# A change to a kernel

A Trainium2 kernel in Tile. Each change is traced through the code before it is run; then its result is given, and at the end why.

## The inputs

From the reference program:

~~~python
D_MODEL = 1024
BATCH = 1
SEQ = 512
DEPTH = 1
CTX_LEN = 256
GRID_W = 64
D_MIX = D_MODEL
GLA_WIDTH = D_MIX // 2
GLA_HEADS = 4
GLA_DK = 64
GLA_DV = GLA_WIDTH // GLA_HEADS
GLA_QK = GLA_HEADS * GLA_DK
GLA_RANK = 16
GLA_GATE_NORM = 16.0
GLA_CHUNK = 64
S5_WIDTH = D_MIX - GLA_WIDTH
S5_CH = 16
S5_GROUPS = S5_WIDTH // S5_CH
S5_STATE = 64
N_EXPERTS = 32
TOP_K = 4
D_FF = D_MODEL
SWIGLU_ALPHA = 1.702
SWIGLU_LIMIT = 7.0
MOE_BLOCK = 128
EPS = 1e-6
IN_SPLITS = (GLA_QK, 2 * GLA_QK, 2 * GLA_QK + GLA_WIDTH, 2 * GLA_QK + 2 * GLA_WIDTH,
             2 * GLA_QK + 2 * GLA_WIDTH + 2 * GLA_RANK)
IN_COLS = IN_SPLITS[-1] + S5_WIDTH
kernel_name = "hybrid_gla_s5_moe_prefix_dit"
_first_inputs = setup_inputs
_narrow_inputs = setup_inputs
~~~

The reference program's inputs, by name, type and shape:

~~~text
x: float32 [1, 512, 1024]
c: float32 [1, 1024]
ctx: float32 [1, 256, 1024]
c_ctx: float32 [1024]
ada_w: float32 [1, 1024, 6144]
ada_b: float32 [1, 6144]
norm_mix_w: float32 [1, 1024]
w_in: float32 [1, 1024, 2080]
gla_lr_up: float32 [1, 2, 16, 256]
gla_lr_bias: float32 [1, 2, 256]
gla_norm_w: float32 [1, 128]
s5_lam_re: float32 [1, 2, 32, 64]
s5_lam_im: float32 [1, 2, 32, 64]
s5_log_dt: float32 [1, 2, 32]
s5_b_re: float32 [1, 2, 32, 64, 16]
s5_b_im: float32 [1, 2, 32, 64, 16]
s5_c_re: float32 [1, 2, 32, 16, 64]
s5_c_im: float32 [1, 2, 32, 16, 64]
s5_d: float32 [1, 512]
glu_w: float32 [1, 512, 512]
glu_b: float32 [1, 512]
w_out: float32 [1, 1024, 1024]
norm_ffn_w: float32 [1, 1024]
router_w: float32 [1, 1024, 32]
router_b: float32 [1, 32]
exp_w_gu: float32 [1, 32, 1024, 2048]
exp_b_gu: float32 [1, 32, 2048]
exp_w_down: float32 [1, 32, 1024, 1024]
exp_b_down: float32 [1, 32, 1024]
final_norm_w: float32 [1024]
~~~

## The kernel

This version passes the check below. Parts that the changes do not touch are left out, as marked.

~~~python
import math
from contextlib import ExitStack
import numpy as np
import concourse.bass as bass
import concourse.tile as tile
from concourse import mybir
from concourse._compat import with_exitstack
F32 = mybir.dt.float32
F32R = mybir.dt.float32r
BF = mybir.dt.bfloat16
I32 = mybir.dt.int32
I16 = mybir.dt.int16
U32 = mybir.dt.uint32
AF = mybir.ActivationFunctionType
OP = mybir.AluOpType
AX = mybir.AxisListType
PSUM = bass.MemoryType.PSUM
D = 1024
L = 512
LC = 256
P = 128
KT = D // P
EPS = 1e-6
PI = math.pi
C1 = 6.28125
C2 = 0.0019350051879882812
C3 = 2 * PI - C1 - C2
MAGIC = 1.5 * 2.0 ** 23
PLACES = 13
ORDER = (12, 2, 6, 0, 1, 4, 7, 5, 3, 9, 8, 10, 11)
NSLOT2 = 2
# ... lines 32 to 42 stand in the diff
def hybrid_layer_kernel(ctx, tc, I, out, tap=None, stage=99):
    nc = tc.nc
    if tap is None:
        tap = lambda *a: None
    keep_ = ctx.enter_context(tc.tile_pool(name="keep", bufs=1))
    S = ctx.enter_context(tc.tile_pool(name="slots", bufs=1))
    dram = ctx.enter_context(tc.tile_pool(name="dram", bufs=1, space=bass.MemoryType.DRAM))
    H = ctx.enter_context(tc.tile_pool(name="halves", bufs=1))
    pro = ExitStack()
    psum = pro.enter_context(tc.tile_pool(name="psum", bufs=1, space=PSUM))
    consts = pro.enter_context(tc.tile_pool(name="consts", bufs=1))
    W = pro.enter_context(tc.tile_pool(name="whalves", bufs=1))
    small = pro.enter_context(tc.tile_pool(name="small", bufs=2))
    V = nc.vector
    def place(n, name, shape=(P, 2048), dt=F32):
        return S.tile(list(shape), dt, name=name, tag=f"n{n}")
    def half(n, name, shape=(P, 1024), dt=F32):
        return H.tile(list(shape), dt, name=name, tag=f"h{n}")
    def whalf(name, shape=(P, 1024), dt=F32, n=None):
        if n is None:
            return W.tile(list(shape), dt, name=name, tag="w", bufs=HALVES["w"])
        return W.tile(list(shape), dt, name=name, tag=f"w{n}")
    def work(name, shape=(P, 512), dt=F32):
        return small.tile(list(shape), dt, name=name, tag="t2k", bufs=4)
    def bank(name):
        return psum.tile([P, 512], F32, name=name, tag="b", bufs=6)
    sides_ = [0]
    def side(name, n=None):
        if n is None:
            sides_[0] ^= 1
            n = sides_[0]
        return psum.tile([P, 512], F32, name=name, tag=f"c{n}")
    ident = keep_.tile([P, P], F32, name="ident")
# ... lines 76 to 82 left out
    V.tensor_reduce(eye16, ident.rearrange("p (g c) -> p c g", c=16), AX.X, OP.add)
    restart = consts.tile([P, 512], F32, name="restart")
    nc.gpsimd.memset(restart, 1.0)
    nc.gpsimd.memset(restart.rearrange("p (c t) -> p c t", t=P)[:, :, 0:1], 0.0)
    keep = consts.tile([P, 2, P], I32, name="keep")
    for z in range(2):
        V.tensor_scalar(keep[:, z], io, 0.0, None, OP.is_gt if z == 0 else OP.is_lt)
    def transpose(ps, src, k=P):
        nc.tensor.transpose(ps, src, ident[:k, :k])
# ... lines 92 to 103 stand in the diff
    nc.scalar.dma_start(rows[32:40], I["norm_mix_w"].rearrange("o (r p) -> (o r) p", p=P))
    lamr = consts.tile([64, 64], F32, name="lamr")
# ... lines 106 to 129 stand in the diff
    xc = [xcs[:, 4 * j:4 * j + 4] for j in range(2)]
    win = I["w_in"][0].rearrange("(k p) n -> p k n", p=P)
    def load(name, src):
        ws = []
        for j in range(src.shape[1] // 2):
            w = whalf(f"{name}_w{j}", (P, 2, 512))
            nc.sync.dma_start(w, src[:, 2 * j:2 * j + 2])
            ws.append(w)
# ... lines 138 to 204 stand in the diff
            def col(c0):
# ... lines 206 to 270 stand in the diff
        eng.tensor_tensor(tmp, a[1], b[1], op=OP.mult)
        eng.tensor_tensor(o[0], o[0], tmp, op=OP.subtract)
# ... lines 273 to 285 stand in the diff
            transpose(pb[:, c * 32:(c + 1) * 32], bv[:, c], 32)
# ... lines 287 to 294 stand in the diff
            a = a[:, :, ::-1]
        if channel_first:
            return a.rearrange("p g (o k) -> p g o k", o=1).to_broadcast([P, n, 16, 8])
        return a.rearrange("p g (k o) -> p g k o", o=1).to_broadcast([P, n, 8, 16])
    def over_powers(m, d, channel_first, g0=0, n=16):
        a = m[:, d * 16 + g0:d * 16 + g0 + n]
        if channel_first:
            return a.rearrange("p g (c o) -> p g c o", o=1).to_broadcast([P, n, 16, 8])
        return a.rearrange("p g (o c) -> p g o c", o=1).to_broadcast([P, n, 8, 16])
    wt = {}
    def chunk_weights(d):
        pr_, pi_ = powers(0, d, d == 1, 0, True), powers(1, d, d == 1, 0, True)
# ... lines 307 to 312 stand in the diff
                t = work("wtmp", (P, 4, 16, 8))
# ... lines 314 to 337 stand in the diff
        for j in range(2):
            cl.append([place(3 + 4 * j + r, f"cl{j}{r}", (P, 2, 8, 8, 16)) for r in range(2)])
            for d in range(2):
                g0 = j * 8
                c0, c1 = over_powers(cc_[0], d, False, g0, 8), over_powers(cc_[1], d, False, g0, 8)
                pr0, pi0 = powers(0, d, d == 0, 1, False, g0, 8), powers(1, d, d == 0, 1, False, g0, 8)
                for o, a, b, op in ((cl[j][0][:, d], pr0, pi0, (0, 1)), (cl[j][1][:, d], pr0, pi0, (1, 0))):
                    m0, m1 = ((c0, pr0), (c1, pi0)) if op[0] == 0 else ((c1, pr0), (c0, pi0))
                    for g in range(0, 8, 4):
                        gs = slice(g, g + 4)
                        cd = work("wtmp", (P, 4, 8, 16))
                        V.tensor_tensor(o[:, gs], m0[0][:, gs], m0[1][:, gs], op=OP.mult)
                        V.tensor_tensor(cd, m1[0][:, gs], m1[1][:, gs], op=OP.mult)
                        V.tensor_tensor(o[:, gs], o[:, gs], cd, op=OP.add if op[0] == 0 else OP.subtract)
    def lags():
        for j in range(2):
            lag = work("lag", (P, 2, 15, 16))
            pl = side("plag")
            for ti in range(2):
                def out_(q):
                    return pl[32 * q:32 * q + 32, ti * 240:(ti + 1) * 240], ti * 4 + q, j * 8 + ti * 4 + q
                for d in range(2):
                    for r in range(2):
                        for q in range(4):
                            o, gl_, gp = out_(q)
                            w8 = cl[j][r][:, d, gl_].rearrange("p k c -> p (k c)")
                            src = w8[:, 0:112] if d == 0 else w8[:, 16:128]
                            dst = o[:, 128:240] if d == 0 else o[:, 0:112]
                            nc.tensor.matmul(dst, bd[r][:, d * 16 + gp], src, start=(r == 0), stop=(r == 1),
                                             skip_group_check=True)
# ... lines 368 to 373 left out
            nc.scalar.activation(lag.rearrange("p t k c -> p (t k c)"), pl[:, :480], AF.Copy)
            for ti in range(2):
                t = j * 2 + ti
                V.scalar_tensor_tensor(lag[:, ti, 7], eye16, cols[:, 40 + t:41 + t], lag[:, ti, 7], op0=OP.mult, op1=OP.add)
            nc.sync.dma_start(ld[j * 256:(j + 1) * 256].rearrange("(t q) k -> q t k", q=P), lag.rearrange("p t k c -> p t (k c)"))
    def distances(j):
        TZ.append(place(9 + j, f"TZ{j}", (P, 16, P)))
        tz = TZ[j].rearrange("(c s) g n -> s c g n", s=8)
        for s_ in range(8):
# ... lines 383 to 432 stand in the diff
        return xcs[:, k, lo:lo + n]
    def unit(w, h, o, opens, lhs, rhs):
        for kk in range(2):
            k = 2 * h + kk
            nc.tensor.matmul(o, lhs(k, w[:, kk]), rhs(k, w[:, kk]), start=opens and k == 0, stop=k == KT - 1,
                             skip_group_check=True)
    def project(name, c0, outs, also=None):
        for h in range(4):
            w = wcols(name, c0, h)[0]
# ... lines 442 to 448 left out
        return wk
    pu = [bank(f"pu{t}") for t in range(4)]
    puc = [bank(f"puc{t}") for t in range(2)]
    outs = []
# ... lines 453 to 495 stand in the diff
    udc = dram.tile([512, LC], F32, name="udc")
    with tc.high_priority():
      for t in range(4):
        uT = work("uT")
# ... lines 500 to 510 stand in the diff
        nc.sync.dma_start(U[j][:, :, 64:96], udc[f].rearrange("(g c) (s w) -> (c s) g w", c=16, s=8))
    tap("U0", U[0])
    XV = keep_.tile([P, 16, 2, 2, 65], F32, name="XV", tag="xv")
    vt = []
    def chunk_inputs(h):
# ... lines 516 to 522 stand in the diff
                for r in range(2):
                    for g2 in range(2):
                        nc.tensor.matmul(pv[g2 * 64:(g2 + 1) * 64, (d * 2 + r) * 96:(d * 2 + r + 1) * 96],
                                         wt[d][r][:, gp, g2 * 64:(g2 + 1) * 64], U[g2][:, gp, :],
                                         start=True, stop=True)
            pvv = pv[:, :384].rearrange("p (d r w) -> p d r w", d=2, r=2)
            nc.scalar.activation(bass.AP(tensor=XV.tensor, offset=XV.offset + gp * 260 + 1,
                                         ap=[list(XV.ap[0]), [129, 2], [65, 2], [1, 64]]), pvv[..., 0:64], AF.Copy)
# ... lines 531 to 570 left out
    nc.scalar.activation(kc2, kc2, AF.Exp, scale=1.0 / 16)
    qd, kd = {}, {}
    sc = consts.tile([P, 2, 2, 4, 3], F32, name="sc")
    for z in range(2):
# ... lines 575 to 577 left out
        cv = cum.rearrange("p h (c t) -> p h c t", t=P)
        mid, last = (63, 127) if z == 0 else (64, 0)
# ... lines 580 to 588 left out
        nc.scalar.activation(kd[z], cum, AF.Exp, scale=-1.0 / 16)
    se = consts.tile([P, 2, 2, 4, 3], F32, name="se")
    nc.scalar.activation(se, sc, AF.Exp, scale=1.0 / 16)
    outs = []
    for t in range(4):
        outs.append((pk[t], True, colsl(t), lambda k, wk: hlat(k)))
        if t >= 2:
# ... lines 596 to 602 stand in the diff
        nc.scalar.activation(kT[:, t], pk[2 + t], AF.Copy)
    nc.scalar.activation(kcT.rearrange("p h t -> p (h t)"), pkc, AF.Copy)
    nc.sync.dma_start(gq[:, 0:2], qT)
    nc.sync.dma_start(gq[:, 2:4], kT)
    for z in range(2):
        V.tensor_tensor(kc2[:, z], kc2[:, z], kcT, op=OP.mult)
    for z in range(2):
        qdl = V.tensor_tensor(qd[z], qd[z], qT, op=OP.mult)
        kdl = V.tensor_tensor(kd[z], kd[z], kT, op=OP.mult)
    def pairs(n, d, g0, ng):
        w, m = 16 >> n, 1 << n
        cv = vt[d][:, g0:g0 + ng].rearrange("p g r (c b) -> p g r c b", b=2 * m)
# ... lines 615 to 617 left out
        V.tensor_tensor(ta, first, re, op=OP.mult)
        V.tensor_tensor(tb, first[:, :, ::-1], im, op=OP.mult)
        V.tensor_tensor(second, second, ta, op=OP.add)
        V.tensor_tensor(second, second, tb, op=OP.add)
# ... lines 622 to 633 left out
    def spread(d, g0, ng, first, step, swap=False):
# ... lines 635 to 643 left out
        V.tensor_tensor(ta, spread(d, 0, 16, src, step), re, op=OP.mult)
        V.tensor_tensor(tb, spread(d, 0, 16, src, step, True), im, op=OP.mult)
        V.tensor_tensor(to, to, ta, op=OP.add)
        return V.tensor_tensor(to, to, tb, op=OP.add)
# ... lines 648 to 653 left out
        src, dst = xv(n, 64 - n), xv(n + 8, 56 - n)
        sa = small.tile([P, 16, 2, 2], F32, name="sa")
        sb = small.tile([P, 16, 2, 2], F32, name="sb")
        V.tensor_tensor(sa, src, lr64, op=OP.mult)
        V.tensor_tensor(sb, src[:, :, :, ::-1], lx64, op=OP.mult)
        V.tensor_tensor(sa, sa, sb, op=OP.add)
        V.tensor_tensor(dst, sa, dst, op=OP.add)
# ... lines 661 to 668 left out
    outs = []
    for t in range(6):
        outs.append((pv[t], True, (lambda k, wk, t=t: hlat(k, t * P, P) if t < 4 else hctx(k, (t - 4) * P, P)), weights))
# ... lines 672 to 695 left out
        pb = bank("pkt")
# ... lines 697 to 739 left out
    bias = bias_parts(tc, dram, I, whalf, work)
# ... lines 741 to 790 left out
        sq_, rs = head_norm(ov)
# ... lines 792 to 836 left out
    ordered.enter_context(tc.manual_schedule(engines={mybir.EngineType.SP}))
# ... lines 838 to 882 left out
    R = route_constants(tc, mt, io, ident)
# ... lines 884 to 902 left out
        sq = work("sq2", (P, 512), BF)
# ... lines 904 to 906 left out
        pb = bank("pgl")
# ... lines 908 to 929 left out
        nc.scalar.activation(z_, pz, AF.Sigmoid, bias=cols[:, 48 + b:49 + b])
        V.tensor_tensor(s5T[:, b], z_, yg[:, b], op=OP.mult)
    ordered.close()
    h2d = dram.tile([L, D], F32, name="h2d")
    acc = dram.tile([L, D], F32, name="acc")
    for t in range(4):
        nc.sync.dma_start(x1[t], I["x"][0, t * P:(t + 1) * P])
    A2, B2 = half(4, "A2"), half(5, "B2")
    brow_(B2, 1)
    brow_(A2, 2)
# ... lines 940 to 949 stand in the diff
    lg = R["lg"]
    def marks_():
        return small.tile([P, NE, 4], F32, name="oh", bufs=1)
    nt = [{} for t in range(4)]
    def begun(t):
        nt[t]["m0"] = small.tile([P, 1], F32, name=f"m0{t}", bufs=1)
        V.tensor_scalar(nt[t]["m0"], ss2[t][:, 0:1], 1.0 / D, EPS, OP.mult, OP.add)
    def stat(t):
        ms, rt = [small.tile([P, 1], F32, name=name) for name in ("ms", "rt")]
# ... lines 959 to 961 left out
    def norm(t):
        ms, rt = nt[t]["root"]
        r0, e = [small.tile([P, 1], F32, name=name) for name in ("r0", "e")]
        V.reciprocal(r0, rt)
        V.scalar_tensor_tensor(e, r0, ms, r0, op0=OP.mult, op1=OP.mult)
        V.tensor_scalar(e, e, -0.5, 1.5, OP.mult, OP.add)
        nt[t]["rs"] = small.tile([P, 1], F32, name="rs")
        V.tensor_tensor(nt[t]["rs"], r0, e, op=OP.mult)
# ... lines 970 to 1000 left out
    ordered.enter_context(tc.manual_schedule(engines={getattr(mybir.EngineType, o) for o in ORD}))
# ... lines 1002 to 1057 left out
NE = 32
# ... lines 1059 to 1063 left out
def route_constants(tc, mt, io, ident):
    nc = tc.nc
    V = nc.vector
    at = [0]
# ... lines 1068 to 1082 left out
    R = {}
# ... lines 1084 to 1114 left out
    V.scalar_tensor_tensor(qcol, mul, float(L), qcol, op0=OP.mult, op1=OP.add)
# ... lines 1116 to 1145 left out
    V = tc.nc.vector
# ... lines 1147 to 1152 left out
    V.tensor_copy(R["mb"][:, t], R["mask"][:, t])
def places(tc, R, bank):
    nc = tc.nc
    V = nc.vector
    mb, mask, one, posm = [R[k] for k in ("mb", "mask", "one", "posm")]
# ... lines 1158 to 1171 left out
    V = nc.vector
# ... lines 1173 to 1177 left out
    V.tensor_tensor(e4, e4, es.to_broadcast([P, 4, 4]), op=OP.mult)
# ... lines 1179 to 1188 left out
def moe_phase(ctx, tc, I, out, place, half, dram, transpose, R, x1, h2d, acc, modd):
    nc = tc.nc
    V = nc.vector
    psum = ctx.enter_context(tc.tile_pool(name="psm", bufs=1, space=PSUM))
    def bank(tag, bufs=1):
        return psum.tile([P, 512], F32, name=tag, tag=tag, bufs=bufs)
    rest = bank("rest")
    mc = ctx.enter_context(tc.tile_pool(name="mc", bufs=1))
    cnt, cnti, posm, tv, iot, pid, ie = [R[k] for k in ("cnt", "cnti", "posm", "tv", "iot", "pid", "ie")]
    qcol, emod, mul, bparts, eqe, uno, tok = [R[k] for k in ("qcol", "emod", "mul", "bparts", "eqe", "uno", "tok")]
    mw = ctx.enter_context(tc.tile_pool(name="mw", bufs=2))
    S2 = ctx.enter_context(tc.tile_pool(name="slots2", bufs=NSLOT2))
    turns = [0]
    def ring(name, shape=(P, 2048), dt=F32, at=None):
# ... lines 1203 to 1208 left out
        return S2.tile(list(shape), dt, name=name, tag="s")
# ... lines 1210 to 1250 left out
    def table(pm, tve, early=False):
# ... lines 1252 to 1261 left out
        a = mw.tile([P, 2], F32, name="a_")
# ... lines 1263 to 1272 left out
        V.tensor_tensor(a, tk, mul, op=OP.mult)
# ... lines 1274 to 1282 left out
        for s, (src, n, c0, c1) in enumerate(((h22, 2 * L, 0, 512), (h24, 4 * L, 512, 768))):
# ... lines 1284 to 1290 left out
    def turn(name, src, paired=False):
        blocks = src.rearrange("p (m r j) -> p m j r", r=P, j=2) if paired else src.rearrange("p (m j r) -> p m j r", r=P, j=2)
        o = mw.tile([P, 6, P], F32, name=name, bufs=1)
        for c0, c1 in ((0, 4), (4, 6)):
            pb = bank("turn", 2)
            for i in range(c0, c1):
                transpose(pb[:, (i - c0) * P:(i - c0 + 1) * P], blocks[:, i // 2, i % 2])
            nc.scalar.activation(o[:, c0:c1].rearrange("p b r -> p (b r)"), pb[:, :(c1 - c0) * P], AF.Copy)
        return o
# ... lines 1300 to 1327 left out
        sg = mw.tile([P, 256], F32, name="sgm")
        V.tensor_scalar(at, pg[:, 0:256], 7.0, None, OP.min)
        nc.scalar.activation(sg, at, AF.Sigmoid, scale=1.702)
        V.tensor_scalar(li, pg[:, 256:512], 7.0, -7.0, OP.min, OP.max)
        V.scalar_tensor_tensor(at, li, 1.0, at, op0=OP.add, op1=OP.mult)
        V.tensor_tensor(at, at, sg, op=OP.mult)
# ... lines 1334 to 1361 left out
        ps = slice(p * 64, (p + 1) * 64)
# ... lines 1363 to 1379 left out
        for s, (dst, n, src) in enumerate(((acc2, 2 * L, y), (acc4, 4 * L, yr))):
# ... lines 1381 to 1383 left out
    def add(i, ps, first, second, start=True):
        t, q = divmod(i, 2)
        ts = slice(t * P, (t + 1) * P)
# ... lines 1387 to 1391 left out
    def up(xT, gu, e96, when=None, between={}, pieces=1):
        on_pe = when(nc.tensor) if when else None
        at = mw.tile([P, 768], F32, name="at", bufs=1)
# ... lines 1395 to 1419 left out
        xn = gather(1, tabs[1][0])
    xT = turn("xT", x0_)
# ... lines 1422 to 1439 left out
        V.tensor_tensor(cme, cme, more, op=OP.mult)
# ... lines 1441 to 1451 left out
    ordered.enter_context(tc.manual_schedule(engines={mybir.EngineType.PE}))
# ... lines 1453 to 1471 left out
        at = up(xT, gus.pop(e), e96s[e], when(e), between, PIECES[min(e, 2)])
# ... lines 1473 to 1487 left out
    ss = mc.tile([P, 4, 2], F32, name="ssf")
# ... lines 1489 to 1498 left out
    ordered.enter_context(tc.manual_schedule(engines={getattr(mybir.EngineType, o) for o in ("PE", "DVE", "Activation")}))
# ... lines 1500 to 1505 left out
        ps = bank(tags[i], 2 if tags[i][0] == "t" else 1)
# ... lines 1507 to 1527 left out
            pm = mw.tile([P, 4, 1], F32, name="pm", bufs=1)
# ... lines 1529 to 1549 left out
    rs = rstd(nc, mc, st, D)
# ... lines 1551 to 1556 left out
def rstd(nc, pool, ss, n):
    return rstd_inv(nc, pool, *rstd_root(nc, pool, ss, n))
def rstd_root(nc, pool, ss, n):
    w = ss.shape[1]
    ms = pool.tile([P, w], F32, name="ms")
# ... lines 1562 to 1570 left out
    nc.vector.tensor_tensor(e, r0, ms, op=OP.mult)
    nc.vector.tensor_tensor(e, e, r0, op=OP.mult)
    nc.vector.tensor_scalar(e, e, -0.5, 1.5, OP.mult, OP.add)
    rs = pool.tile([P, w], F32, name="rs")
    nc.vector.tensor_tensor(rs, r0, e, op=OP.mult)
# ... lines 1576 to 1594 left out
~~~

## The check

Each version is built for the chip and then run in the instruction-level simulator with its race detector on. The run must end, and the outputs must be finite and agree with the reference within bounds. A version can fail by a data race, a semaphore race, a deadlock, NaN or inf, wrong values, a read of memory that it has not written, or a refusal by the build. The simulator fills memory that was never written with NaN and refuses most reads of bytes that still belong to an earlier tile. Tile gives a tile its slot at its first write; tiles of one tag take their slots in the order in which the code first writes them, while other ready work may be reordered; a deadlock over slots is found when the kernel is built.

## Change 1, to the kernel above

~~~diff
--- before.py
+++ after.py
@@ -32,11 +32,10 @@
 NHALF = 6
 HALVES = {"w": 3}
 STEEP = 640.0
-AFTER = (1, 2, 3, 4)
-LOW0 = 7
-LOW1 = 17
-COND0 = 9
-COND = 2
+ADA1 = (7, 8, 9, 10)
+LOW = 20
+COND0 = 12
+CHUNK0 = 14
 def raw(t, offset, dims):
     return bass.AP(tensor=t.tensor, offset=t.offset + offset, ap=[list(d) for d in dims])
 @with_exitstack
@@ -92,12 +91,6 @@
     NR, NR2 = 40, 12
     rows = consts.tile([NR, P], F32, name="rows")
     rows2 = consts.tile([NR2, P], F32, name="rows2")
-    xt = []
-    for i in range(6):
-        t = half(i, f"xt{i}")
-        src = I["x"][0, i * P:(i + 1) * P] if i < 4 else I["ctx"][0, (i - 4) * P:(i - 3) * P]
-        nc.sync.dma_start(t, src)
-        xt.append(t)
     nc.scalar.dma_start(rows[0:8], I["c"].rearrange("o (r p) -> (o r) p", p=P))
     nc.scalar.dma_start(rows[8:16], I["c_ctx"].rearrange("(r p) -> r p", p=P))
     nc.scalar.dma_start(rows[16:32], I["ada_b"][:, 0:2 * D].rearrange("o (r p) -> (o r) p", p=P))
@@ -106,24 +99,10 @@
     lami = consts.tile([64, 64], F32, name="lami")
     ldt = consts.tile([64, 1], F32, name="ldt")
     nc.gpsimd.dma_start(ldt, I["s5_log_dt"].rearrange("o d (g a) -> (o d g) a", a=1))
+    nc.gpsimd.dma_start(lamr, I["s5_lam_re"].rearrange("o d g p -> (o d g) p"))
     nc.gpsimd.dma_start(lami, I["s5_lam_im"].rearrange("o d g p -> (o d g) p"))
-    nc.gpsimd.dma_start(lamr, I["s5_lam_re"].rearrange("o d g p -> (o d g) p"))
-    for g2 in range(2):
-        nc.gpsimd.dma_start(rows2[0:4].rearrange("t (q g c) -> t g q c", q=4, g=2)[:, g2],
-                            I["s5_d"][0, g2 * 256:(g2 + 1) * 256].rearrange("(t q c) -> t q c", t=4, q=4))
-    nc.gpsimd.dma_start(rows2[4:8], I["gla_lr_bias"].rearrange("o z (r p) -> (o z r) p", p=P))
-    nc.gpsimd.dma_start(rows2[8:12], I["glu_b"].rearrange("o (r p) -> (o r) p", p=P))
     brows = keep_.tile([32, 2, 2048], F32, name="brows", tag="xv")
-    for r, bn in enumerate(("s5_b_re", "s5_b_im")):
-        for d in range(2):
-            nc.scalar.dma_start(brows[d * 16:(d + 1) * 16, r].rearrange("q (h n) -> q h n", h=2),
-                                I[bn][0, d].rearrange("(h q) p c -> q h (p c)", h=2))
-    crow = [place(11 + r, f"crow{r}", (32, 16, 2, 64)) for r in range(2)]
-    def output_rows():
-        for r, cn in enumerate(("s5_c_re", "s5_c_im")):
-            for d in range(2):
-                for g2 in range(2):
-                    nc.sync.dma_start(crow[r][d * 16:(d + 1) * 16, :, g2], I[cn][0, d, g2 * 16:(g2 + 1) * 16])
+    crow = [place(11 + r, f"crow{r}", (32, 2, 16, 64)) for r in range(2)]
     t32s = whalf("t32s", (64, 16, 64))
     xn = [place(j, f"xn{j}", (P, 4, L)) for j in range(2)]
     xcs = place(2, "xc", (P, KT, LC))
@@ -138,67 +117,128 @@
         return ws
     def wcols(name, c0, h):
         return load(f"{name}{h}", win[:, 2 * h:2 * h + 2, c0:c0 + 512])
+    xt = [half(i, f"xt{i}") for i in range(6)]
     adac = [[], []]
     ahead = {}
-    for p in range(2):
+    def conditioning(p):
         for k in range(KT):
             if k % 2 == 0:
                 t = place(3 + 4 * p + k // 2, f"ada{p}{k}", (P, 2, 2, 512))
             nc.sync.dma_start(t[:, k % 2], I["ada_w"][0, k * P:(k + 1) * P, 0:2 * D].rearrange("p (c n) -> p c n", c=2)[:, :, p * 512:(p + 1) * 512])
             adac[p].append(t[:, k % 2])
-        if p == 0:
-            for h in range(2):
-                ahead["wu", h] = wcols("wu", 1568, h)
-    output_rows()
+    gates_w = half(0, "gates_w", (P, 768))
+    lrs = gates_w[:, 0:256].rearrange("p (k r) -> p k r", k=KT)
+    gw = gates_w[:, 256:768].rearrange("p (z n) -> p z n", z=2)
+    gnw = consts.tile([P, P], F32, name="gnw")
+    rwt = small.tile([P, KT, 32], F32, name="rwt", bufs=1)
+    rbb = small.tile([P, 32], F32, name="rbb", bufs=1)
+    def early_loads():
+     with tc.manual_schedule(engines={mybir.EngineType.SP}):
+        for i in range(4):
+            nc.sync.dma_start(xt[i], I["x"][0, i * P:(i + 1) * P])
+        conditioning(0)
+        ahead["wu", 0] = wcols("wu", 1568, 0)
+        for i in range(2):
+            nc.sync.dma_start(xt[4 + i], I["ctx"][0, i * P:(i + 1) * P])
+        for r, bn in enumerate(("s5_b_re", "s5_b_im")):
+            for d in range(2):
+                nc.sync.dma_start(brows[d * 16:(d + 1) * 16, r].rearrange("q (h n) -> q h n", h=2),
+                                  I[bn][0, d].rearrange("(h q) p c -> q h (p c)", h=2))
+        ahead["wu", 1] = wcols("wu", 1568, 1)
+        conditioning(1)
+        for r, cn in enumerate(("s5_c_re", "s5_c_im")):
+            for d in range(2):
+                nc.sync.dma_start(crow[r][d * 16:(d + 1) * 16].rearrange("q h c p -> q h (c p)"),
+                                  I[cn][0, d].rearrange("(h q) c p -> q h (c p)", h=2))
+        nc.sync.dma_start(lrs, win[:, :, 1536:1568])
+        for q in range(4):
+            for z in range(2):
+                nc.sync.dma_start(gw[q * 32 + z * 16:q * 32 + (z + 1) * 16, z], I["gla_lr_up"][0, z])
+        nc.sync.dma_start(gnw, raw(I["gla_norm_w"], 0, [[0, P], [1, P]]))
+        nc.sync.dma_start(rwt, I["router_w"][0].rearrange("(k p) e -> p k e", p=P))
+        nc.sync.dma_start(rbb, raw(I["router_b"], 0, [[0, P], [1, 32]]))
+    V.memset(gw, 0.0)
+    early_loads()
+    for g2 in range(2):
+        nc.gpsimd.dma_start(rows2[0:4].rearrange("t (q g c) -> t g q c", q=4, g=2)[:, g2],
+                            I["s5_d"][0, g2 * 256:(g2 + 1) * 256].rearrange("(t q c) -> t q c", t=4, q=4))
+    nc.gpsimd.dma_start(rows2[4:8], I["gla_lr_bias"].rearrange("o z (r p) -> (o z r) p", p=P))
+    nc.gpsimd.dma_start(rows2[8:12], I["glu_b"].rearrange("o (r p) -> (o r) p", p=P))
     pr = bank("ps_rows")
     transpose(pr[:, :NR], rows, NR)
     cols = consts.tile([P, NR + NR2], F32, name="cols")
     nc.vector.tensor_copy(cols[:, :NR], pr[:, :NR])
     sg = consts.tile([P, 16], F32, name="sg")
-    nc.scalar.activation(sg, cols[:, 0:16], AF.Sigmoid)
     stc = consts.tile([P, KT, 32], F32, name="stc")
-    nc.gpsimd.memset(stc, 0.0)
-    for j in range(2):
-        nc.vector.tensor_tensor(stc[:, :, j], cols[:, 8 * j:8 + 8 * j], sg[:, 8 * j:8 * j + 8], op=OP.mult)
-    for i in range(6):
-        t = xt[i]
+    V.memset(stc, 0.0)
+    def silu():
+        nc.scalar.activation(sg, cols[:, 0:16], AF.Exp, scale=-1.0)
+        V.tensor_scalar(sg, sg, 1.0, None, OP.add)
+        V.reciprocal(sg, sg)
+        for j in range(2):
+            V.tensor_tensor(stc[:, :, j], cols[:, 8 * j:8 + 8 * j], sg[:, 8 * j:8 * j + 8], op=OP.mult)
+    t32n = []
+    def t32(name, n=64):
+        t32n.append(name)
+        return t32s[:, len(t32n) - 1, :n]
+    dt = t32("dt", 1)
+    ea, ang, nn, sn, sh = t32("ea"), t32("ang"), t32("nn"), t32("sn"), t32("sh")
+    def decays():
+        nc.scalar.activation(dt, ldt, AF.Exp)
+        V.tensor_scalar(ea, lamr, dt, None, OP.mult)
+        V.tensor_scalar(ang, lami, dt, None, OP.mult)
+        nc.scalar.activation(ea, ea, AF.Exp)
+    def angles():
+        V.tensor_scalar(nn, ang, 1.0 / (2 * PI), MAGIC, OP.mult, OP.add)
+        V.tensor_scalar(nn, nn, MAGIC, None, OP.subtract)
+        for cc in (C1, C2, C3):
+            V.scalar_tensor_tensor(ang, nn, -cc, ang, op0=OP.mult, op1=OP.add)
+        V.tensor_scalar(ang, ang, 3.1415925, -3.1415925, OP.min, OP.max)
+        nc.scalar.activation(sn, ang, AF.Sin)
+        nc.scalar.activation(sh, ang, AF.Sin, scale=0.5)
+    def squares(i):
         sq = work("sq", (P, D), BF)
         ss = small.tile([P, 1], F32, name="ss")
-        nc.scalar.activation(sq, t, AF.Square, accum_out=ss)
-        rs = rstd(nc, small, ss, D)
-        nc.vector.tensor_scalar(t, t, rs, None, OP.mult)
+        nc.scalar.activation(sq, xt[i], AF.Square, accum_out=ss)
+        return ss
+    def scaled_tokens(i, ss):
+        V.tensor_scalar(xt[i], xt[i], rstd(nc, small, ss, D), None, OP.mult)
+    def turned_tokens(i):
+        t = xt[i]
         for hh in range(2):
-            pb = bank(f"xT{i}{hh}")
+            pb = bank(f"xT{i}{hh}") if i < 4 else side(f"xT{i}{hh}")
             for b in range(4):
                 transpose(pb[:, b * P:(b + 1) * P], t[:, (hh * 4 + b) * P:(hh * 4 + b + 1) * P])
-            if i < 4:
-                dst = xn[hh][:, :, i * P:(i + 1) * P]
+            dst = xn[hh][:, :, i * P:(i + 1) * P] if i < 4 else xc[hh][:, :, (i - 4) * P:(i - 3) * P]
+            src = pb.rearrange("p (b t) -> p b t", t=P)
+            if hh:
+                V.tensor_copy(dst, src)
             else:
-                dst = xc[hh][:, :, (i - 4) * P:(i - 3) * P]
-            nc.scalar.activation(dst, pb.rearrange("p (b t) -> p b t", t=P), AF.Copy)
-    gates_w = half(0, "gates_w", (P, 768))
-    lrs = gates_w[:, 0:256].rearrange("p (k r) -> p k r", k=KT)
-    nc.sync.dma_start(lrs, win[:, :, 1536:1568])
-    gw = gates_w[:, 256:768].rearrange("p (z n) -> p z n", z=2)
-    nc.gpsimd.memset(gw, 0.0)
-    gnw = consts.tile([P, P], F32, name="gnw")
-    nc.gpsimd.dma_start(gnw, raw(I["gla_norm_w"], 0, [[0, P], [1, P]]))
+                nc.scalar.activation(dst, src, AF.Copy)
     A1, B1, pa = [], [], []
     def shifts(p, k):
         if k == 0:
-            pa.append(side(f"ps_ada{p}", 0) if p else bank(f"ps_ada{p}"))
+            pa.append(side(f"ps_ada{p}", 0))
         for c in range(2):
             for hh in range(2):
                 q = 2 * c + hh
                 nc.tensor.matmul(pa[p][32 * q:32 * q + 32, :256], stc[:, k, :], adac[p][k][:, c, hh * 256:(hh + 1) * 256],
                                  start=(k == 0), stop=(k == KT - 1), skip_group_check=True)
     def columns(p):
+        eng = nc.gpsimd if p else V
         with tc.high_priority():
             mrow = work("mrow", (P, 256))
-            nc.vector.tensor_copy(mrow, pa[p][:, :256])
-            pm = side("ps_mod", 0) if p else bank("ps_mod")
+            if p:
+                nc.scalar.activation(mrow, pa[p][:, :256], AF.Copy)
+            else:
+                V.tensor_copy(mrow, pa[p][:, :256])
+            pm = side("ps_mod", 1)
             for b in range(2):
                 transpose(pm[:, b * P:(b + 1) * P], mrow[:, b * P:(b + 1) * P])
+            if p:
+                pms = consts.tile([P, 256], F32, name="pms")
+                nc.scalar.activation(pms, pm[:, :256], AF.Copy)
+                pm = pms
             pmv = pm[:, :256].rearrange("p (b c h j) -> p c h b j", b=2, c=2, h=2)
             A1.append(consts.tile([P, 2, 4], F32, name=f"A1{p}"))
             B1.append(consts.tile([P, 2, 4], F32, name=f"B1{p}"))
@@ -206,65 +246,19 @@
                 return cols[:, c0 + 4 * p:c0 + 4 * p + 4].rearrange("p (h b) -> p h b", h=2)
             for j in range(2):
                 a_, b_ = [o[p][:, j].rearrange("p (h b) -> p h b", h=2) for o in (A1, B1)]
-                nc.vector.scalar_tensor_tensor(a_, pmv[:, 1, :, :, j], 1.0, col(24), op0=OP.add, op1=OP.add)
-                nc.vector.tensor_tensor(a_, a_, col(32), op=OP.mult)
-                nc.vector.tensor_tensor(b_, pmv[:, 0, :, :, j], col(16), op=OP.add)
-    for k in range(KT):
-        shifts(0, k)
-    columns(0)
-    t32n = []
-    def t32(name, n=64):
-        t32n.append(name)
-        return t32s[:, len(t32n) - 1, :n]
-    pr2 = side("ps_pq", 1)
-    transpose(pr2[:, :NR2], rows2, NR2)
-    V.tensor_copy(cols[:, NR:], pr2[:, :NR2])
-    dt = t32("dt", 1)
-    nc.scalar.activation(dt, ldt, AF.Exp)
-    ea, ang, nn, sn, sh = t32("ea"), t32("ang"), t32("nn"), t32("sn"), t32("sh")
-    V.tensor_scalar(ea, lamr, dt, None, OP.mult)
-    V.tensor_scalar(ang, lami, dt, None, OP.mult)
-    nc.scalar.activation(ea, ea, AF.Exp)
-    V.tensor_scalar(nn, ang, 1.0 / (2 * PI), MAGIC, OP.mult, OP.add)
-    V.tensor_scalar(nn, nn, MAGIC, None, OP.subtract)
-    for cc in (C1, C2, C3):
-        V.scalar_tensor_tensor(ang, nn, -cc, ang, op0=OP.mult, op1=OP.add)
-    V.tensor_scalar(ang, ang, 3.1415925, -3.1415925, OP.min, OP.max)
-    nc.scalar.activation(sn, ang, AF.Sin)
-    nc.scalar.activation(sh, ang, AF.Sin, scale=0.5)
+                eng.tensor_tensor(a_, pmv[:, 1, :, :, j], one_more[:, p].rearrange("p (h b) -> p h b", h=2), op=OP.add)
+                eng.tensor_tensor(a_, a_, col(32), op=OP.mult)
+                eng.tensor_tensor(b_, pmv[:, 0, :, :, j], col(16), op=OP.add)
     lb = [t32("lbr"), t32("lbi")]
     ff = [t32("ffr"), t32("ffi")]
-    V.tensor_tensor(sh, sh, sh, op=OP.mult)
-    V.tensor_scalar(sh, sh, -2.0, 1.0, OP.mult, OP.add)
-    V.tensor_tensor(lb[0], ea, sh, op=OP.mult)
-    V.tensor_tensor(lb[1], ea, sn, op=OP.mult)
     den, t0 = t32("den"), t32("t0")
-    V.tensor_tensor(den, lamr, lamr, op=OP.mult)
-    V.tensor_tensor(t0, lami, lami, op=OP.mult)
-    V.tensor_tensor(den, den, t0, op=OP.add)
-    V.reciprocal(den, den)
-    V.tensor_scalar(nn, lb[0], -1.0, None, OP.add)
-    V.tensor_tensor(ff[0], nn, lamr, op=OP.mult)
-    V.tensor_tensor(t0, lb[1], lami, op=OP.mult)
-    V.tensor_tensor(ff[0], ff[0], t0, op=OP.add)
-    V.tensor_tensor(ff[0], ff[0], den, op=OP.mult)
-    V.tensor_tensor(ff[1], lb[1], lamr, op=OP.mult)
-    V.tensor_tensor(t0, nn, lami, op=OP.mult)
-    V.tensor_tensor(ff[1], ff[1], t0, op=OP.subtract)
-    V.tensor_tensor(ff[1], ff[1], den, op=OP.mult)
-    def pick(ps, src):
-        for g2 in range(2):
-            sel = ident[:64, :64].rearrange("k (d g n) -> k g d n", d=2, g=2)[:, g2]
-            nc.tensor.matmul(ps[g2 * 64:(g2 + 1) * 64], src, sel, start=True, stop=True, skip_group_check=True)
-    pq = side("ps_pq", 1)
-    for i, t in enumerate(lb + ff):
-        pick(pq[:, i * 32:(i + 1) * 32], t)
     pw = consts.tile([P, 2, 9, 32], F32, name="pw")
     fz = consts.tile([P, 2, 32], F32, name="fz")
     V.memset(pw[:, 0, 0], 1.0)
     V.memset(pw[:, 1, 0], 0.0)
-    V.tensor_copy(pw[:, :, 1], pq[:, 0:64].rearrange("p (r g) -> p r g", r=2))
-    V.tensor_copy(fz, pq[:, 64:128].rearrange("p (r g) -> p r g", r=2))
+    bb_ = [consts.tile([P, 32, 16], F32, name=f"bb{r}") for r in range(2)]
+    lv = consts.tile([P, 5, 2, 32], F32, name="lv")
+    lvx = consts.tile([P, 5, 2, 32], F32, name="lvx")
     ctmp = consts.tile([P, 512], F32, name="ctmp")
     def cmul(eng, o, a, b, tmp):
         eng.tensor_tensor(o[0], a[0], b[0], op=OP.mult)
@@ -273,13 +267,44 @@
         eng.tensor_tensor(o[1], a[0], b[1], op=OP.mult)
         eng.tensor_tensor(tmp, a[1], b[0], op=OP.mult)
         eng.tensor_tensor(o[1], o[1], tmp, op=OP.add)
-    for n in (1, 2, 4):
-        bb = [pw[:, r, n:n + 1].to_broadcast([P, n, 32]) for r in range(2)]
-        cmul(V, [pw[:, r, n + 1:2 * n + 1] for r in range(2)], [pw[:, r, 1:n + 1] for r in range(2)], bb,
-             ctmp[:, :n * 32].rearrange("p (k g) -> p k g", g=32))
-    bb_ = [consts.tile([P, 32, 16], F32, name=f"bb{r}") for r in range(2)]
+    def pick(ps, src):
+        for g2 in range(2):
+            sel = ident[:64, :64].rearrange("k (d g n) -> k g d n", d=2, g=2)[:, g2]
+            nc.tensor.matmul(ps[g2 * 64:(g2 + 1) * 64], src, sel, start=True, stop=True, skip_group_check=True)
     pb_ = []
-    for r in range(2):
+    def small_columns():
+        pr2 = side("ps_pq", 1)
+        transpose(pr2[:, :NR2], rows2, NR2)
+        V.tensor_copy(cols[:, NR:], pr2[:, :NR2])
+    def discretized():
+        V.tensor_tensor(sh, sh, sh, op=OP.mult)
+        V.tensor_scalar(sh, sh, -2.0, 1.0, OP.mult, OP.add)
+        V.tensor_tensor(lb[0], ea, sh, op=OP.mult)
+        V.tensor_tensor(lb[1], ea, sn, op=OP.mult)
+        V.tensor_tensor(den, lamr, lamr, op=OP.mult)
+        V.tensor_tensor(t0, lami, lami, op=OP.mult)
+        V.tensor_tensor(den, den, t0, op=OP.add)
+        V.reciprocal(den, den)
+        V.tensor_scalar(nn, lb[0], -1.0, None, OP.add)
+        V.tensor_tensor(ff[0], nn, lamr, op=OP.mult)
+        V.tensor_tensor(t0, lb[1], lami, op=OP.mult)
+        V.tensor_tensor(ff[0], ff[0], t0, op=OP.add)
+        V.tensor_tensor(ff[0], ff[0], den, op=OP.mult)
+        V.tensor_tensor(ff[1], lb[1], lamr, op=OP.mult)
+        V.tensor_tensor(t0, nn, lami, op=OP.mult)
+        V.tensor_tensor(ff[1], ff[1], t0, op=OP.subtract)
+        V.tensor_tensor(ff[1], ff[1], den, op=OP.mult)
+    def picked():
+        pq = side("ps_pq", 1)
+        for i, t in enumerate(lb + ff):
+            pick(pq[:, i * 32:(i + 1) * 32], t)
+        V.tensor_copy(pw[:, :, 1], pq[:, 0:64].rearrange("p (r g) -> p r g", r=2))
+        V.tensor_copy(fz, pq[:, 64:128].rearrange("p (r g) -> p r g", r=2))
+        for n in (1, 2, 4):
+            bb = [pw[:, r, n:n + 1].to_broadcast([P, n, 32]) for r in range(2)]
+            cmul(V, [pw[:, r, n + 1:2 * n + 1] for r in range(2)], [pw[:, r, 1:n + 1] for r in range(2)], bb,
+                 ctmp[:, :n * 32].rearrange("p (k g) -> p k g", g=32))
+    def input_rows(r):
         pb = side(f"ps_b{r}", 1)
         bv = brows[:, r].rearrange("q (s c) -> q c s", c=16)
         for c in range(16):
@@ -287,8 +312,16 @@
         bt = work("bt")
         nc.scalar.activation(bt, pb, AF.Copy)
         pb_.append(bt.rearrange("p (c g) -> p g c", g=32))
-    fb = [fz[:, r].rearrange("p (g o) -> p g o", o=1).to_broadcast([P, 32, 16]) for r in range(2)]
-    cmul(V, bb_, pb_, fb, ctmp.rearrange("p (g c) -> p g c", c=16))
+    def input_matrix():
+        fb = [fz[:, r].rearrange("p (g o) -> p g o", o=1).to_broadcast([P, 32, 16]) for r in range(2)]
+        cmul(V, bb_, pb_, fb, ctmp.rearrange("p (g c) -> p g c", c=16))
+    def long_decays():
+        V.tensor_copy(lv[:, 0].rearrange("p r (g d) -> p r g d", d=2), pw[:, :, 8].rearrange("p r (d g) -> p r g d", d=2))
+        for n in range(4):
+            a = [lv[:, n, r] for r in range(2)]
+            cmul(V, [lv[:, n + 1, r] for r in range(2)], a, a, ctmp[:, :32])
+        V.tensor_scalar(lvx[:, :, 0], lv[:, :, 1], -1.0, None, OP.mult)
+        V.tensor_copy(lvx[:, :, 1], lv[:, :, 1])
     def powers(r, d, rising, first, channel_first, g0=0, n=16):
         a = pw[:, r, first:first + 8, d * 16 + g0:d * 16 + g0 + n].rearrange("p k g -> p g k")
         if not rising:
@@ -307,6 +340,11 @@
         br_, bi_ = over_powers(bb_[0], d, True), over_powers(bb_[1], d, True)
         wr = [place(3 + 4 * d + r, f"w{'ri'[r]}{d}", (P, 16, 16, 8)) for r in range(2)]
         wt[d] = [place(5 + 4 * d + r, f"wt{d}{r}", (P, 16, P)) for r in range(2)]
+        def turn(r, g):
+            pb = side("ps_w", 1)
+            for j in range(4):
+                transpose(pb[:, j * P:(j + 1) * P], wr[r][:, g + j].rearrange("p c k -> p (c k)"))
+            nc.scalar.activation(wt[d][r][:, g:g + 4].rearrange("p g s -> p (g s)"), pb, AF.Copy)
         for g in range(0, 16, 4):
             gs = slice(g, g + 4)
             for r, (o, a, b, op) in enumerate(((wr[0], pr_, pi_, OP.subtract), (wr[1], pi_, pr_, OP.add))):
@@ -314,24 +352,22 @@
                 V.tensor_tensor(o[:, gs], br_[:, gs], a[:, gs], op=OP.mult)
                 V.tensor_tensor(t, bi_[:, gs], b[:, gs], op=OP.mult)
                 V.tensor_tensor(o[:, gs], o[:, gs], t, op=op)
-                pb = side("ps_w", 1)
-                for j in range(4):
-                    transpose(pb[:, j * P:(j + 1) * P], o[:, g + j].rearrange("p c k -> p (c k)"))
-                nc.scalar.activation(wt[d][r][:, gs].rearrange("p g s -> p (g s)"), pb, AF.Copy)
+        return [(turn, r, g) for g in range(0, 16, 4) for r in range(2)]
     cc_ = [consts.tile([P, 32, 16], F32, name=f"cc{r}") for r in range(2)]
     def output_columns():
         for r in range(2):
             pb = side(f"ps_c{r}", 1)
-            cv = crow[r].rearrange("q c g p -> q c (g p)")
             for c in range(16):
-                transpose(pb[:, c * 32:(c + 1) * 32], cv[:, c], 32)
+                for h in range(2):
+                    nc.tensor.matmul(pb[h * 64:(h + 1) * 64, c * 32:(c + 1) * 32], crow[r][:, h, c], ident[:32, :32],
+                                     start=True, stop=True, skip_group_check=True)
             nc.scalar.activation(cc_[r], pb.rearrange("p (c g) -> p g c", g=32), AF.Copy, scale=-1.0 if r else 1.0)
     cl, TZ, bd = [], [], []
     ld = dram.tile([512, 240], F32, name="ld")
     def output_weights():
         for r in range(2):
             bd.append(whalf(f"bd{r}", (P, 32, 32), n=3 + r))
-            nc.gpsimd.memset(bd[r], 0.0)
+            V.memset(bd[r], 0.0)
             for g2 in range(2):
                 hs = slice(g2 * 64, (g2 + 1) * 64)
                 nc.scalar.activation(bd[r][hs, :, g2 * 16:(g2 + 1) * 16], bb_[r][hs], AF.Copy)
@@ -383,50 +419,53 @@
             nc.sync.dma_start(tz[s_], ld[j * 256:(j + 1) * 256, (7 - s_) * 16:(15 - s_) * 16].rearrange("(g c) w -> c g w", c=16))
     modd = dram.tile([8, 512], F32, name="modd")
     def condition():
-        ring = keep_.tile([P, 2, 2048], F32, name="adb2", tag="xv")
+        ring = keep_.tile([P, 4, 1024], F32, name="adb2", tag="xv")
+        mob = whalf("mob", (P, 2, 512), n=5)
         def step(g, k):
             if k == 0:
                 pa2.append(side(f"pa2{g}", 0))
-            t = ring[:, k % 2]
-            nc.sync.dma_start(t, I["ada_w"][0, k * P:(k + 1) * P, 2048 + g * 2048:4096 + g * 2048])
+            n = (g * KT + k) % 4
+            if n < 2:
+                ts = [ring[:, 2 * n + i] for i in range(2)]
+            else:
+                ts = [half(2 * n - 2 + i, "adb3") for i in range(2)]
+            for i, t in enumerate(ts):
+                c = 2048 + g * 2048 + i * 1024
+                nc.sync.dma_start(t, I["ada_w"][0, k * P:(k + 1) * P, c:c + 1024])
             for q in range(4):
-                nc.tensor.matmul(pa2[g][32 * q:32 * q + 32, :], stc[:, k, :], t[:, q * 512:(q + 1) * 512],
+                nc.tensor.matmul(pa2[g][32 * q:32 * q + 32, :], stc[:, k, :], ts[q // 2][:, q % 2 * 512:q % 2 * 512 + 512],
                                  start=(k == 0), stop=(k == KT - 1), skip_group_check=True)
             if k == KT - 1:
-                with tc.high_priority():
-                    o, b = work("mo"), work("mb")
-                    nc.gpsimd.memset(b, 0.0)
-                    nc.sync.dma_start(b[::32], I["ada_b"][0, 2048 + g * 2048:4096 + g * 2048].rearrange("(q n) -> q n", q=4))
-                    V.tensor_tensor(o, b, pa2[g], op=OP.add)
-                    nc.sync.dma_start(modd[g * 4:g * 4 + 4], o[::32])
+                nc.scalar.activation(mob[:, g], pa2[g], AF.Copy)
+        def finish():
+            for g in range(2):
+                b = work("mb")
+                nc.gpsimd.memset(b, 0.0)
+                nc.sync.dma_start(b[::32], I["ada_b"][0, 2048 + g * 2048:4096 + g * 2048].rearrange("(q n) -> q n", q=4))
+                V.tensor_tensor(mob[:, g], mob[:, g], b, op=OP.add)
+                nc.sync.dma_start(modd[g * 4:g * 4 + 4], mob[::32, g])
         pa2 = []
-        return step
+        return step, finish
     lrT = half(1, "lrT", (P, L + LC))
     def sides(p):
         return (0, L, xn[p]), (1, LC, xc[p])
-    def modulate(p):
+    def modulate(p, ms=(0, 1)):
         with tc.high_priority():
             for kk in range(4):
-                for m, n, src in sides(p):
-                    h, a, b = src[:, kk], A1[p][:, m, kk:kk + 1], B1[p][:, m, kk:kk + 1]
-                    if (kk + m) % 2:
-                        last = nc.scalar.activation(h, h, AF.Identity, bias=b, scale=a)
+                for m in ms:
+                    h, a, b = sides(p)[m][2][:, kk], A1[p][:, m, kk:kk + 1], B1[p][:, m, kk:kk + 1]
+                    if p or kk % 2:
+                        nc.scalar.activation(h, h, AF.Identity, bias=b, scale=a)
                     else:
                         V.tensor_scalar(h, h, a, b, OP.mult, OP.add)
-        return last
-    def low_rank(p):
-        for m, n, src in sides(p):
+    def low_rank():
+        for m, n, src in ((0, L, xn), (1, LC, xc)):
             pl = side("pl", 1)
-            for kk in range(4):
-                nc.tensor.matmul(pl[32 * kk:32 * kk + 32, :n], lrs[:, 4 * p + kk], src[:, kk], start=True, stop=True,
+            for k in range(KT):
+                kk = k % 4
+                nc.tensor.matmul(pl[32 * kk:32 * kk + 32, :n], lrs[:, k], src[k // 4][:, kk], start=k < 4, stop=k >= 4,
                                  skip_group_check=True)
-            o = lrT[:, m * L:m * L + n]
-            with tc.high_priority():
-                if p == 0:
-                    nc.scalar.activation(o, pl[:, :n], AF.Copy)
-                else:
-                    V.tensor_tensor(o, o, pl[:, :n], op=OP.add)
-    modulate(0)
+            nc.scalar.activation(lrT[:, m * L:m * L + n], pl[:, :n], AF.Copy)
     def hlat(k, lo=0, n=L):
         return xn[k // 4][:, k % 4, lo:lo + n]
     def hctx(k, lo=0, n=LC):
@@ -453,43 +492,73 @@
     for t in range(4):
         outs.append((pu[t], True, colsl(t), lambda k, wk: hlat(k)))
         outs.append((puc[t // 2][:, (t % 2) * LC:(t % 2 + 1) * LC], t % 2 == 0, colsl(t), lambda k, wk: hctx(k)))
-    ahead["wu", 2] = wcols("wu", 1568, 2)
-    cond = condition()
+    cond, cond_end = condition()
     todo_c = [(g, k) for g in range(2) for k in range(KT)]
-    with tc.manual_schedule(engines={mybir.EngineType.PE}):
-        late = list(range(4, KT))
-        for k in range(4):
-            shifts(1, k)
-        for i, (h, o) in enumerate([(h, o) for h in range(4) for o in outs]):
-            if i == LOW0:
-                low_rank(0)
+    one_more = consts.tile([P, 2, 4], F32, name="one_more")
+    with tc.manual_schedule(engines={mybir.EngineType.PE, mybir.EngineType.Activation}):
+        ss = [squares(i) for i in range(2)]
+        transpose(pr[:, :NR], rows, NR)
+        V.tensor_copy(cols[:, :NR], pr[:, :NR])
+        silu()
+        V.tensor_scalar(one_more.rearrange("p a b -> p (a b)"), cols[:, 24:32], 1.0, None, OP.add)
+        decays()
+        scaled_tokens(0, ss[0])
+        scaled_tokens(1, ss[1])
+        turned_tokens(0)
+        ss.append(squares(2))
+        turned_tokens(1)
+        shifts(0, 0)
+        scaled_tokens(2, ss[2])
+        ss.append(squares(3))
+        turned_tokens(2)
+        shifts(0, 1)
+        shifts(0, 2)
+        scaled_tokens(3, ss[3])
+        turned_tokens(3)
+        for k in range(3, KT):
+            shifts(0, k)
+        angles()
+        discretized()
+        columns(0)
+        modulate(0, (0,))
+        w = [ahead["wu", h][0] for h in range(2)]
+        unit(w[0], 0, *outs[0])
+        small_columns()
+        unit(w[0], 0, *outs[2])
+        picked()
+        ss += [squares(i) for i in range(4, 6)]
+        for i in range(4, 6):
+            scaled_tokens(i, ss[i])
+        unit(w[0], 0, *outs[4])
+        input_rows(0)
+        turned_tokens(4)
+        unit(w[0], 0, *outs[6])
+        input_rows(1)
+        input_matrix()
+        turned_tokens(5)
+        modulate(0, (1,))
+        turns = chunk_weights(0)
+        late = list(range(KT))
+        ahead["wu", 2] = wcols("wu", 1568, 2)
+        for i, (h, o) in list(enumerate([(h, o) for h in range(4) for o in (outs if h else outs[0::2] + outs[1::2])]))[4:]:
+            if i == 8:
                 ahead["wu", 3] = wcols("wu", 1568, 3)
-            if i == LOW1:
-                low_rank(1)
             unit(ahead["wu", h][0], h, *o)
-            if i >= COND0 and (i - COND0) % COND == 0:
-                cond(*todo_c.pop(0))
-            if late and i in AFTER:
-                shifts(1, late.pop(0))
+            if i in ADA1:
+                for k in range(2):
+                    shifts(1, late.pop(0))
                 if not late:
                     columns(1)
-                    last = modulate(1)
-    with tc.issue_after(last.ins):
-        chunk_weights(0)
-        chunk_weights(1)
-        output_columns()
-        output_weights()
-    for q in range(4):
-        for z in range(2):
-            nc.sync.dma_start(gw[q * 32 + z * 16:q * 32 + (z + 1) * 16, z], I["gla_lr_up"][0, z])
-    lv = consts.tile([P, 5, 2, 32], F32, name="lv")
-    V.tensor_copy(lv[:, 0].rearrange("p r (g d) -> p r g d", d=2), pw[:, :, 8].rearrange("p r (d g) -> p r g d", d=2))
-    for n in range(4):
-        a = [lv[:, n, r] for r in range(2)]
-        cmul(V, [lv[:, n + 1, r] for r in range(2)], a, a, ctmp[:, :32])
-    lvx = consts.tile([P, 5, 2, 32], F32, name="lvx")
-    V.tensor_scalar(lvx[:, :, 0], lv[:, :, 1], -1.0, None, OP.mult)
-    V.tensor_copy(lvx[:, :, 1], lv[:, :, 1])
+                    modulate(1)
+                    turns += chunk_weights(1)
+                    long_decays()
+            if i == LOW:
+                low_rank()
+            if i >= COND0 and todo_c:
+                cond(*todo_c.pop(0))
+            if i >= CHUNK0 and turns:
+                f, *a = turns.pop(0)
+                f(*a)
     Us = [place(11 + j, f"U{j}") for j in range(2)]
     U = [t[:, 0:1536].rearrange("p (g w) -> p g w", w=96) for t in Us]
     ud = dram.tile([512, L], F32, name="ud")
@@ -500,11 +569,16 @@
         nc.scalar.activation(uT, pu[t], AF.Copy)
         nc.sync.dma_start(ud[t * P:(t + 1) * P], uT)
         uTc = work("uTc", (P, 8, 32))
-        V.tensor_copy(uTc.rearrange("p s c -> p c s"),
-                      puc[t // 2][:, (t % 2) * LC:(t % 2 + 1) * LC].rearrange("p (c s) -> p c s", s=8))
+        nc.scalar.activation(uTc.rearrange("p s c -> p c s"),
+                             puc[t // 2][:, (t % 2) * LC:(t % 2 + 1) * LC].rearrange("p (c s) -> p c s", s=8), AF.Copy)
         nc.sync.dma_start(udc[t * P:(t + 1) * P], uTc.rearrange("p s c -> p (s c)"))
+    for f, *a in turns:
+        f(*a)
+    output_columns()
+    output_weights()
     for g, k in todo_c:
         cond(g, k)
+    cond_end()
     for j in range(2):
         f = slice(j * 256, (j + 1) * 256)
         nc.sync.dma_start(U[j][:, :, 0:64], ud[f].rearrange("(g c) (s w) -> (c s) g w", c=16, s=8))
@@ -516,7 +590,7 @@
         if h:
             return
         for d in range(2):
-            vt.append(whalf(f"vt{d}", (P, 16, 2, 32), n=None if d else 5))
+            vt.append(whalf(f"vt{d}", (P, 16, 2, 32), n=5 - d))
         for gp in range(16):
             pv = bank("pv") if gp % 3 == 2 else side("pv")
             for d in range(2):
@@ -596,7 +670,8 @@
             outs.append((pkc[:, (t - 2) * LC:(t - 1) * LC], t == 2, colsl(t), lambda k, wk: hctx(k)))
     lags()
     project("wqk", 0, outs, chunk_inputs)
-    qT, kT = whalf("qT", (P, 2, L)), whalf("kT", (P, 2, L))
+    qk = place(10, "qk", (P, 4, L))
+    qT, kT = qk[:, 0:2], qk[:, 2:4]
     kcT = work("kcT", (P, 2, LC))
     for t in range(2):
         nc.scalar.activation(qT[:, t], pk[t], AF.Copy, scale=0.125)
@@ -940,10 +1015,6 @@
     nfw = whalf("nfw", n=4)
     nc.gpsimd.dma_start(nfw, raw(I["norm_ffn_w"], 0, [[0, P], [1, D]]))
     V.scalar_tensor_tensor(A2, A2, 1.0, nfw, op0=OP.add, op1=OP.mult)
-    rwt = small.tile([P, KT, 32], F32, name="rwt", bufs=1)
-    nc.gpsimd.dma_start(rwt, I["router_w"][0].rearrange("(k p) e -> p k e", p=P))
-    rbb = small.tile([P, 32], F32, name="rbb", bufs=1)
-    nc.gpsimd.dma_start(rbb, raw(I["router_b"], 0, [[0, P], [1, 32]]))
     w1 = [out_weights(1, part) for part in range(2)]
     for t in range(4):
         mixed(0, t, mix(0, t, w01, 1, pm0[t]))
~~~

### Trace

1. The hunks, in the diff's order.
 - Constants: `AFTER`, `LOW0`, `LOW1` and `COND` go; `ADA1`, `LOW`, `CHUNK0` come and `COND0` becomes 12.
 - Loads: the `xt` DMAs leave the top and go into `early_loads`, under a manual SP order. The `brows`, `crow`, `lrs`, `gw`, `gnw`, `rwt` and `rbb` loads go there too. `crow` becomes (32, 2, 16, 64).
 - Tiles: `xt = [half(i, ...)]` uses tags h0..h5. `gates_w = half(0, ...)` uses h0. `V.memset(gw, 0.0)` stands just above `early_loads()`.
 - Prologue arithmetic becomes functions: `silu`, `decays`, `angles`, `squares`, `scaled_tokens`, `turned_tokens`, `discretized`, `picked`, `input_rows`, `input_matrix`, `long_decays`. Banks are tag b (6) and c0/c1.
 - `columns(1)` runs on GpSimd from an SBUF copy `pms`; `one_more` is new.
 - `chunk_weights` returns its transposes as a list; `output_columns` uses matmuls against `ident[:32, :32]`.
 - `condition` gets a ring of four, two of its places in halves h2..h5, and `mob` in w5 with a `finish`.
 - `low_rank` accumulates over all eight k; one PE and Activation order covers the phase.
 - `uTc` is copied on ScalarE; `vt` uses tags w5 and w4; `qk` uses place 10; the late `rwt` and `rbb` loads are removed.

2. Halves, tag by tag. `H` is a pool with `bufs=1`, and `half` sets `tag=f"h{n}"`. So each of h0..h5 is one slot.
 - h0 is asked for by `xt[0]` and by `gates_w`.
 - h1 is asked for by `xt[1]` and by `lrT`.
 - h2..h5 are asked for by `xt[2..5]` and then by `adb3` (n = 2 gives 2 and 3; n = 3 gives 4 and 5).

 A slot goes to a tile at its first write, in code order within the tag, so what matters is the first writes.

3. h1 and h2..h5. `xt[1]` is first written by the second DMA of `early_loads`. `lrT` is first written by `nc.scalar.activation(lrT[:, m * L:...` in `low_rank`, at i = 20, after `turned_tokens(1)`. The `adb3` tiles come at i = 14 (n = 2) and i = 15 (n = 3). `xt[2..5]` are last read in `turned_tokens(2..5)`, all before the i loop. These tags pass from one tile to the next with the readers already earlier in the PE order.

4. h0. Is `xt[0]` written before `gates_w`? The `tile()` calls stand in that order (`xt = [half(i, ...` first, `gates_w = half(0, "gates_w", (P, 768))` later), but the calls give no slot. The first writes in the code are:
 - `V.memset(gw, 0.0)`, where `gw = gates_w[:, 256:768]...`, so this writes `gates_w`.
 - then `early_loads()`, whose first instruction is `nc.sync.dma_start(xt[0], I["x"][0, 0:128])`.

 So `gates_w` is written first and takes h0, and `xt[0]` has to wait until `gates_w` is released. In the version before, the memset stood after the loop that used up `xt`, with `xt[0]` loaded at the top; that order is now turned round.

5. When is `gates_w` released? Its release depends on all accessors of the tile. Printed ones are:
 - `nc.sync.dma_start(lrs, win[:, :, 1536:1568])` in `early_loads`;
 - eight DMAs into `gw` in the same function;
 - the `low_rank` matmuls, which read `lrs[:, k]`.

 The first of these is on SP. `early_loads` runs under `tc.manual_schedule(engines={mybir.EngineType.SP})`, so SP keeps the written order: `xt[0]` is the first DMA of the block, and `lrs` comes after conditioning(0), `wu` 0, `ctx`, `brows`, `wu` 1, conditioning(1) and `crow`.

6. Does a cycle close? `xt[0]`'s DMA needs h0, which needs the release of `gates_w`. That needs the `lrs` DMA, which stands behind `xt[0]`'s DMA on SP. This is one cycle with no free schedule.

 A second cycle does not use the SP order. `low_rank` reads `lrs` with `src = xn[...]`, and `xn[hh][:, :, 0:128]` is written by `turned_tokens(0)` from `xt[0]`. So the release of `gates_w` needs data that come from `xt[0]`.

 Could h0 have a second slot? The pool has `bufs=1` and `half` passes no `bufs`. Could the scheduler put the DMA before the memset? Other ready work may be reordered, but first writes of one tag may not. Neither way out is open: the build stops on a slot wait that cannot end.

7. Tag w: `HALVES["w"]` is 3. First writes in code order are `wu0`, `wu1`, then `t32s` at `decays` (`nc.scalar.activation(dt, ldt, AF.Exp)`). Then `wu2` needs the slot of `wu0`, last read at i = 7 while `wu2` is first read at i = 16. `wu3` is loaded at i = 8 and takes the next slot. No cycle shows.

8. Tag b: `pr` first, then eight `xT` banks for i < 4, then `pu0..3` at `outs[0], [2], [4], [6]`, then `puc0`, `puc1`. At the ninth allocation the earlier banks have been read by copies ahead in order. The h = 0 order `outs[0::2] + outs[1::2]` keeps `puc[0]` with `opens` true first (t = 0) and then false for t = 1. The second transpose into `pr` repeats the same values.

9. Tags c0/c1: `pa[0]` is in c0 and is read by `columns(0)` before the sides of `turned_tokens(4)`. `pa[1]` opens c0 at i = 7 and is read at i = 10; `pa2[0]` opens c0 at i = 12. `low_rank` and `ps_w` share c1 in PE order. `low_rank` writes 32-partition groups with `start=k < 4`, one per quadrant, and zero regions are per bank and quadrant, so these groups stay apart.

10. Engines: GpSimd in `columns(1)` reads `pms`, `one_more` and `cols`, all SBUF, so the rule that GpSimd cannot touch PSUM holds. `one_more` is written before `columns(0)`. The `crow` layout gives `crow[r][:, h, c]` of 32 x 64, output 64 x 32, which fits. `mob` in w5 is last read in `finish`, ahead of `vt[0]`.

11. `qk` in place 10 follows `wt[1][1]` and shares the tag with `TZ[1]`. The call of `distances` is left out, so this rests open and the verdict does not use it.

12. Weighing. The h0 cycle is certain on every schedule, because it needs only one slot, the order of two first writes and the SP order. It is met at build time, before any simulated value or race. Nothing else found comes earlier. The forecast is a deadlock over the slot h0 between `gates_w` and `xt[0]`.

Verdict before the run: it deadlocks (chance of passing: 4 in 100).

### Result

The version deadlocked.

~~~text
DeadlockException: Deadlock detected!
Tile xt0_111 (needed by I-124, InstDMACopy from kernel.py::138) is waiting for a slot of tag 'h0' of pool 'halves' (bufs=1); all of that tag's slots are held by gates_w_117.
If the tiles on a line above must be live at the same time, raise bufs= for their tag or give some of them another tag.
  line 1662, in kernel: with tile.TileContext(nc, schedule_with_timeline_sim=True) as tc:
~~~

## Trying a fix

Steps 4 to 6 of the trace found this fault. The message's holder `gates_w_117` is the tile that `V.memset(gw, 0.0)` writes first, and its waiter `xt0_111` at I-124 is step 4's first load in `early_loads()`, both on the single slot of `h0`.

~~~diff
--- before.py
+++ after.py
@@ -151,4 +151,5 @@
                 nc.sync.dma_start(crow[r][d * 16:(d + 1) * 16].rearrange("q h c p -> q h (c p)"),
                                   I[cn][0, d].rearrange("(h q) c p -> q h (c p)", h=2))
+        V.memset(gw, 0.0)
         nc.sync.dma_start(lrs, win[:, :, 1536:1568])
         for q in range(4):
@@ -158,5 +159,4 @@
         nc.sync.dma_start(rwt, I["router_w"][0].rearrange("(k p) e -> p k e", p=P))
         nc.sync.dma_start(rbb, raw(I["router_b"], 0, [[0, P], [1, 32]]))
-    V.memset(gw, 0.0)
     early_loads()
     for g2 in range(2):
~~~

`xt[0]` now takes `h0` first, and the memset still precedes the eight loads into `gw`. On SP only `lrs` and what follows wait for `turned_tokens(0)`. The loads needed before that, `wu` 0 and 1 among them, which precede `t32s` in tag w, stand earlier, so no cycle returns. The memset is in a block that orders only SP, so Vector can run `scaled_tokens(0)` first. The risk left is a hidden fault, such as place 10. Chance of passing: 82 in 100.

The patched version passed the check.

The run confirms the patched order and shows no second deadlock, so the feared conflict over place 10 did not occur; it was not run on a chip. The patch cures the fault and keeps the whole change. The `lrs`, `gw`, `gnw`, `rwt` and `rbb` loads, in SP order, cannot start before `turned_tokens(0)` has finished with `xt[0]`. No other printed place needs the same repair.

## Why change 1 failed

The slot rule, stated with the check, decides the case: a tile gets its slot at its first write, and first writes of one tag keep code order, whatever the order of the `tile()` calls. Before the change the `xt` loads stood at the top, and both the `lrs` DMA and the memset of `gw` stood after the loop that used up `xt`, so h0 passed from `xt[0]` to `gates_w`.

On a chip. The build stops while the instructions are being ordered, so no program exists and nothing reaches a chip.

The trace in hindsight. Steps 4 to 6 decided it.

Step 8 gives the order of tag b correctly, 1 + 8 + 4 + 2 = 15 tiles. It looks only at the "ninth allocation", but `bank` has six slots, so the seventh is already a reuse; the copies stand ahead in order there too. Step 7's "`wu2` needs the slot of `wu0`" does not follow: `t32s` shares the three slots and is last read in `picked()`, ahead of the last read of `wu0` at i = 7, so its slot can come free first.

Step 9's "`pa[1]` opens c0 at i = 7 and is read at i = 10" holds against `ADA1`. Step 11 rested on left-out lines. The passing run settles the doubts of steps 7 to 11 for the patched version in the simulator.

To carry over. When a load is moved earlier or a memset is hoisted, list the first writes of every tile sharing its tag in code order. Where they outnumber the slots, check that one of the holders can be released without the tile that waits; with one slot, that is the only holder.
